# A change to a kernel

A Trainium2 kernel in raw Bass. Each change is traced through the code before it is run; then its result is given, and at the end why.

## The inputs

From the reference program:

~~~python
D_MODEL = 2048
BATCH = 1
SEQ = 512
DEPTH = 1
CHUNK = 64
Q_BLOCK = 128
HEAD_DIM = 128
N_FOX_HEADS = 8
N_SB_HEADS = 8
D_FOX = N_FOX_HEADS * HEAD_DIM
D_SB = N_SB_HEADS * HEAD_DIM
D_MIX = D_FOX + D_SB
D_IN = 4 * D_FOX + 3 * D_SB + N_FOX_HEADS
N_KEYS = 128
N_EXPERTS = N_KEYS * N_KEYS
PEER_HEADS = 8
PEER_TOPK = 16
PEER_DKEY = 256
PEER_HALF = PEER_DKEY // 2
PEER_TOK_BLOCK = 128
EPS = 1e-6
kernel_name = "fox_stickbreak_peer_hybrid_block"
_drawn_inputs = setup_inputs
def setup_inputs(seed: int = 0) -> dict:
    key = jax.random.key(seed)
    ks = jax.random.split(key, 14)
    f32 = jnp.float32
    nrm = lambda k, shape, scale: jax.random.normal(k, shape, f32) * scale
    return {
        "x": jax.random.normal(ks[0], (BATCH, SEQ, D_MODEL), f32),
        "attn_norm_g": 1.0 + nrm(ks[1], (DEPTH, D_MODEL), 0.02),
        "w_in": nrm(ks[2], (DEPTH, D_MODEL, D_IN), D_MODEL ** -0.5),
        "b_forget": 3.0 + nrm(ks[3], (DEPTH, N_FOX_HEADS), 0.5),
        "q_norm_g": 1.0 + nrm(ks[4], (DEPTH, HEAD_DIM), 0.02),
        "k_norm_g": 1.0 + nrm(ks[5], (DEPTH, HEAD_DIM), 0.02),
        "w_out": nrm(ks[6], (DEPTH, D_MIX, D_MODEL), D_MIX ** -0.5),
        "ffn_norm_g": 1.0 + nrm(ks[7], (DEPTH, D_MODEL), 0.02),
        "w_peer_q": nrm(ks[8], (DEPTH, D_MODEL, PEER_HEADS * PEER_DKEY), D_MODEL ** -0.5),
        "peer_sub_keys": nrm(ks[9], (DEPTH, PEER_HEADS, 2, N_KEYS, PEER_HALF), PEER_HALF ** -0.5),
        "peer_u": nrm(ks[10], (DEPTH, N_EXPERTS, D_MODEL), D_MODEL ** -0.5),
        "peer_v": nrm(ks[11], (DEPTH, N_EXPERTS, D_MODEL), PEER_HEADS ** -0.5),
    }
def setup_inputs(seed=0):
    import zlib
    import numpy as np
    out = dict(_drawn_inputs(seed))
    spreads = {}
    factors = {'q_norm_g': 7.606, 'k_norm_g': 6.608}
    for name, (base, spread) in spreads.items():
        noise = np.random.default_rng([zlib.crc32(name.encode()), seed]).standard_normal(out[name].shape)
        drawn = base * np.exp(spread * noise) if base else spread * noise
        out[name] = __import__('jax').numpy.asarray(drawn.astype(out[name].dtype))
    for name, factor in factors.items():
        out[name] = (out[name] * factor).astype(out[name].dtype)
    return out
~~~

## The kernel

This version passes the check below. Parts that the changes do not touch are left out, as marked.

~~~python
from contextlib import ExitStack
import concourse.bass as bass
from concourse import mybir
F32 = mybir.dt.float32
F32R = mybir.dt.float32r
BF16 = mybir.dt.bfloat16
U32 = mybir.dt.uint32
ALU = mybir.AluOpType
ACT = mybir.ActivationFunctionType
AX = mybir.AxisListType
P = 128
T = 512
D = 2048
TB = T // P
KC = D // P
HD = 128
NFOX = 8
NSB = 8
HEADS = NFOX + NSB
PH = 8
TOPK = 16
NKEYS = 128
# ... lines 23 to 41 stand in the diff
MASKED = -1.0e30
N_FOX = 1
N_SB = N_FOX + 4 * NFOX
N_OUT = N_SB + 3 * NSB
N_PQ = N_OUT + CH * (HEADS // 4)
N_PRO = N_PQ + 2 * PH
N_MAIN = N_PRO + GRP * LAG
# ... lines 49 to 55 stand in the diff
M_MAIN = M_PRO + GRP * LAG
ROW_BUFS = 3
TURN_AHEAD = 5
TAIL_SETS = [(0,)] + [(_r, _r + 1) for _r in range(1, LAG, 2)]
# ... lines 60 to 66 stand in the diff
GROUP_SLOTS = []
for _n in SLOT_COUNTS:
    _s = GROUP_SLOTS[-1].stop if GROUP_SLOTS else 0
    GROUP_SLOTS.append(range(_s, _s + _n))
assert GROUP_SLOTS[-1].stop == SLOTS and max(SLOT_COUNTS) <= GM
V_ORDER = [0, *range(LAG, NGRP), *range(1, LAG)]
def group_loads(r):
    return r + 1 + 1 + max(0, r - NMAIN)
# ... lines 75 to 81 left out
def build(nc, x, attn_g, w_in, b_forget, q_g, k_g, w_out, ffn_g, ffn_row, w_pq, sub_keys, u, v, u_rows,
          v_rows, out):
    ctx = ExitStack()
    with ctx:
        def sb(name, shape, dt=F32):
            return ctx.enter_context(nc.sbuf_tensor(name, shape, dt))
# ... lines 88 to 94 stand in the diff
        xl = sb("xl", [P, KC, T], F32R)
        raw = [sb(f"raw{s}", [P, D]) for s in range(2)]
        wh = [sb(f"wh{s}", [P, D], F32R) for s in range(2)]
        wl = [sb(f"wl{s}", [P, D], F32R) for s in range(2)]
        gh = sb("gh", [P, GRP * TD], F32R)
        gl = sb("gl", [P, GRP * TD], F32R)
# ... lines 101 to 108 left out
        stat = sb("stat", [P, 16])
        g_idx = sb("g_idx", [P, SLOTS], U32)
        g_wt = sb("g_wt", [P, SLOTS])
# ... lines 112 to 118 stand in the diff
        q_raw, k_raw, q_sq, k_sq, qn, kn, vT, gT, vtok = (at(512 * i, 512) for i in range(9))
        prob = at(4608, TRI)
        probT = at(4608 + TRI, TRI)
# ... lines 122 to 144 left out
        keysT = at(0, 2 * PH * NKEYS).rearrange("p (j n) -> p j n", n=NKEYS)
# ... lines 146 to 149 left out
        top_i = top_flat.bitcast(U32).rearrange("p (b h c k) -> p b h c k", b=TB, h=PH, c=2)
        idx_f = top_flat.rearrange("p (b h c k) -> p b h c k", b=TB, h=PH, c=2)
        best = at(6144, 512).rearrange("p (b h k) -> p b h k", b=TB, h=PH)
        weight = at(6144, 512).rearrange("p (r k) -> p r k", k=TOPK)
        pos_flat = at(6656, 512).bitcast(U32)
        pos = pos_flat.rearrange("p (b h k) -> p b h k", b=TB, h=PH)
# ... lines 156 to 167 stand in the diff
        h_grp = at(4096, GRP * TD)
        g_grp = at(4096 + GRP * TD, GRP * TD)
        banks = [ctx.enter_context(nc.psum_tensor(f"bank{b}", [P, 512], F32)) for b in range(8)]
        gemm_bank = [banks[4], banks[5]]
# ... lines 172 to 175 left out
        gate_groups = gate_dram.rearrange("c p (g n) -> g p c n", n=GRP * GT)
        act_groups = act_dram.rearrange("(g e) p t -> g p e t", e=GRP)
# ... lines 178 to 187 left out
        freed = [sem(f"gemm_freed{s}") for s in range(2)]
# ... lines 189 to 192 left out
        row_scaled = sem("row_scaled")
# ... lines 194 to 233 left out
        slots_done = sem("slots_done")
        slots_turned = sem("slots_turned")
        slotT_done = sem("slotT_done")
        hot_done = sem("hot_done")
        gate_done = sem("gate_done")
        gate_out = sem("gate_out")
# ... lines 240 to 243 left out
        w_gated = sem("w_gated")
        w_hi = sem("w_hi")
        w_lo = sem("w_lo")
        y_stored = sem("y_stored")
# ... lines 248 to 253 stand in the diff
        dots_act = sem("dots_act")
        coef_done = sem("coef_done")
# ... lines 256 to 258 left out
        def load(sp, k, src, i=0, stride=0):
            s = k % 2
            if isinstance(i, int) and k + stride * i < 2:
                pass
            else:
                sp.wait_ge(lo_done, k - 1 + stride * i)
            sp.dma_start(raw[s][:], src).then_inc(raw_loaded[s], 16)
# ... lines 266 to 276 left out
        def gemm(pe, k, m, i=0, stride=0, mstride=0, width=T, between=None):
            s, b = k % 2, m % 2
            w_h = wh[s][:].rearrange("p (c e) -> p c e", e=P)
            w_l = wl[s][:].rearrange("p (c e) -> p c e", e=P)
            pe.wait_ge(lo_done, k + 1 + stride * i)
            if not (isinstance(i, int) and m + mstride * i < 2):
                pe.wait_ge(freed[b], m // 2 + (mstride // 2) * i)
            dst = gemm_bank[b][:, 0:width]
            for c in range(KC):
                nc.tensor.matmul(dst, w_h[:, c], xh[:, c, 0:width], start=(c == 0), stop=False)
                nc.tensor.matmul(dst, w_h[:, c], xl[:, c, 0:width], start=False, stop=False)
                last = nc.tensor.matmul(dst, w_l[:, c], xh[:, c, 0:width], start=False,
                                        stop=(c == KC - 1))
                if c == KC - 1:
                    last.then_inc(unit_done, 1)
                if between is not None and c % 2 == 1:
                    between(c // 2)
# ... lines 294 to 311 left out
        def add_chunk(dve, k, done, c, set_, i=0, stride=0, dstride=0):
            for tb, bank in enumerate(set_):
# ... lines 314 to 319 left out
                nc.vector.tensor_tensor(dst, bank[:], dst, ALU.add).then_inc(chunk_out, 1)
        def hi_chunk(act, z, c):
            n = KC * z + c
            act.wait_ge(turned, n + 1)
            nc.scalar.activation(xh[:, c, :], TURN_BANKS[c % 6][:], ACT.Copy,
                                 scale=gains[:, z, c:c + 1]).then_inc(xh_done, 1)
# ... lines 326 to 331 left out
        def turn_chunk(pe, z, c):
# ... lines 333 to 335 left out
            for tb in range(TB):
                if c == 0:
                    pe.wait_ge(row_scaled, TB * z + tb + 1)
# ... lines 339 to 341 left out
        def norm_gemm(pe, k, m, z):
# ... lines 343 to 348 left out
            if m >= 2:
                pe.wait_ge(freed[b], m // 2)
# ... lines 351 to 359 left out
        def scale_rows(dve, z, tb):
            dve.wait_ge(inv_done, TB * z + tb + 1)
            nc.vector.tensor_scalar(rows[tb], acc[:, tb, :], stat[:, 8 + tb:9 + tb], None,
                                    ALU.mult).then_inc(row_scaled, 1)
# ... lines 364 to 373 left out
        def evacuated(eng, m, i=0, ms=0):
            eng.wait_ge(freed[m % 2], m // 2 + 1 + (ms // 2) * i)
# ... lines 376 to 384 left out
        def _(sp):
            for tb in range(TB):
                sp.dma_start(acc[:, tb, :], x[tb * P:(tb + 1) * P, :]).then_inc(x_loaded[tb], 16)
# ... lines 388 to 392 left out
            for n in range(3):
                load(sp, n, w_in[n])
            with sp.Fori(0, (N_OUT - 3) // 2) as i:
                for k in (3, 4):
                    load(sp, k, w_in[i * 2 + k], i, 2)
            load(sp, N_OUT, w_out[0])
            load(sp, N_OUT + 1, w_out[1])
            load(sp, N_OUT + 2, w_out[2])
            load(sp, N_OUT + 3, w_out[3])
            for tb in range(TB):
                sp.wait_ge(mix_lo, tb + 1)
                sp.dma_start(acc[:, tb, :], x[tb * P:(tb + 1) * P, :]).then_inc(x_loaded[tb], 16)
            sp.dma_start(x_tok, ffn_row.partition_broadcast(P)).then_inc(gain_loaded, 16)
            with sp.Fori(0, 6) as i:
                for k in (4, 5):
                    load(sp, N_OUT + k, w_out[i * 2 + k], i, 2)
            load(sp, N_PQ, w_pq[0])
# ... lines 410 to 416 stand in the diff
            load(sp, N_PRO + 1, u[1])
            def store_h(et, m, slot, i=0, ms=0):
                evacuated(sp, m, i, ms)
                sp.dma_start(act_dram[et], h_out[slot]).then_inc(h_stored[slot], 16)
            sp.sem_inc(gate_stored, 16)
            for s in range(2):
                sp.sem_inc(h_stored[s], 16)
            for k in range(N_PROUNITS - 1):
# ... lines 425 to 430 stand in the diff
                        sp.dma_start(gate_dram[q], gate_piece).then_inc(gate_stored, 16)
# ... lines 432 to 438 stand in the diff
            sp.wait_ge(gate_stored, 16 * NGC + 16)
            sp.wait_ge(choice_done, 1)
            load_acts(0)
            load_gates(V_ORDER[0])
            load(sp, N_MAIN + 1, u[N_PROUNITS + 1])
            for k in (N_PROUNITS - 2, N_PROUNITS - 1):
                store_h(k, M_PRO + k, k % 2)
            def main_sp(g, v_units, v_next, last):
                for k in range(8):
                    kk = k + 2
                    if kk < 4:
                        src = u[g * 4 + (GRP * LAG + kk)]
                    elif kk < 8:
                        src = v[v_units + (kk - 4)]
                    elif not last:
                        src = u[g * 4 + (GRP * (LAG + 1) + kk - 8)]
                    else:
                        src = v[v_next + (kk - 8)]
                    load(sp, N_MAIN + kk, src, g, 8)
                    if k == 2:
                        sp.wait_ge(w_gated, g * 4 + 4)
                        load_gates(g + LAG)
            main_sp(0, CH * V_ORDER[0], None, False)
            with sp.Fori(1, NMAIN - 1) as g:
                main_sp(g, g * 4 + CH * (LAG - 1), None, False)
            main_sp(NMAIN - 1, CH * V_ORDER[NMAIN - 1], CH * V_ORDER[NMAIN], True)
            def load_group(r):
                sp.wait_ge(w_lo, 4 * (NMAIN + r))
# ... lines 467 to 480 left out
            for c in range(CH):
                sp.wait_ge(chunk_out, 24 + 3 * (4 * (NMAIN + len(TAIL_SETS) - 1) + c + 1))
                sp.dma_start(out_t[:, 0:DB, c * 512:(c + 1) * 512],
                             acc[:, 0:DB, c * 512:(c + 1) * 512]).then_inc(y_stored, 16)
            sp.wait_ge(gather_used, 2 * SLOTS)
            sp.dma_start(out_t[:, DB, :], acc[:, DB, :]).then_inc(y_stored, 16)
            sp.wait_ge(y_stored, 16 * (CH + 1))
        @block.gpsimd
        def _(pool):
# ... lines 490 to 520 left out
            for q in (0, 64):
                nc.gpsimd.tensor_scalar(cr[q:q + PH], minus[q:q + PH], -1.0, None,
                                        ALU.mult).then_inc(decay_ready, 1)
            pool.wait_ge(decay_ready, 6)
            with pool.Fori(0, LO_DVE // 2) as i:
                split_lo(pool, 0, i, 2)
# ... lines 527 to 532 stand in the diff
            def gather(table, slot, n):
                if n >= ROW_BUFS:
                    pool.wait_ge(gather_used, n - ROW_BUFS + 1)
                nc.gpsimd.indirect_dma_start(
                    out=rows_g[n % ROW_BUFS], out_offset=None, in_=table,
                    in_offset=bass.IndirectOffsetOnAxis(ap=g_idx[:, slot:slot + 1], axis=0)
                ).then_inc(gathered[n % ROW_BUFS], 16)
            for r in range(len(GROUP_SLOTS)):
                for j, slot in enumerate(GROUP_SLOTS[r]):
                    gather(u_rows, slot, turn_of(r, j, False))
                for j, slot in enumerate(GROUP_SLOTS[r]):
                    gather(v_rows, slot, turn_of(r, j, True))
        @block.scalar
        def _(act):
            act.wait_ge(const_ready, 1)
            for tb in range(TB):
# ... lines 549 to 551 left out
                nc.scalar.activation(squares, acc[:, tb, :], ACT.Square,
                                     accum_out=stat[:, tb:tb + 1]).then_inc(sumsq_done, 1)
                act.wait_ge(sumsq_done, tb + 1)
                nc.scalar.activation(stat[:, 4 + tb:5 + tb], stat[:, tb:tb + 1], ACT.Sqrt,
                                     bias=eps[:, 0:1], scale=1.0 / D).then_inc(root_done, 1)
# ... lines 557 to 561 left out
            def forget_act():
# ... lines 563 to 565 left out
                nc.scalar.activation(ftmp, ftmp, ACT.Exp, scale=-1.0).then_inc(act_step, 1)
                act.wait_ge(act_step, 2)
                nc.scalar.activation(ftmp, ftmp, ACT.Ln, bias=ones[0:PH, 0:1]).then_inc(act_step, 1)
            def gate_act(p):
                act.wait_ge(unit_done, p * 4 + 5)
                wait_from(act, mixed_done, p)
                nc.scalar.activation(gT, gemm_bank[0][:], ACT.Exp, scale=-1.0).then_inc(freed[0], 1)
            def exp_act(p):
                wait_from(act, pt_done, p * 4)
                for i in range(TB):
                    act.wait_ge(nmax_done, p * 4 + i + 1)
                    nc.scalar.activation(fox_at(prob, i), banks[i][:, 0:(i + 1) * P], ACT.Exp,
                                         bias=fox_stat[:, i:i + 1],
                                         accum_out=fox_stat[:, 4 + i:5 + i]).then_inc(exp_done, 1)
            def square_act(h, c):
                act.wait_ge(freed[(1 + c) % 2], h * 2 + (1 + c) // 2 + 1)
                wait_from(act, qk_normed, h * 2)
                nc.scalar.activation([q_sq, k_sq][c], [q_raw, k_raw][c], ACT.Square).then_inc(sq_done, 1)
            def value_act(k, i=0, stride=0):
                act.wait_ge(unit_done, k + 1 + stride * i)
                nc.scalar.activation(vT, gemm_bank[k % 2][:], ACT.Copy).then_inc(freed[k % 2], 1)
            def rms_act(h):
                for c, buf in enumerate((q_sq, k_sq)):
                    act.wait_ge(ss_done, h * 2 + c + 1)
                    nc.scalar.activation(buf, banks[c][:], ACT.Sqrt, bias=eps[:, 0:1],
                                         scale=1.0 / HD).then_inc(rms_done, 1)
# ... lines 592 to 610 left out
            def query_act(k, i=0):
                act.wait_ge(unit_done, k + 1 + 6 * i)
                nc.scalar.activation(qn, gemm_bank[k % 2][:], ACT.Copy, scale=SCALE).then_inc(freed[k % 2], 1)
            def softplus_act(s):
# ... lines 615 to 619 left out
                nc.scalar.activation(prob, prob, ACT.Exp, scale=-1.0).then_inc(ln_step, 1)
# ... lines 621 to 655 left out
            def mix_split(k):
                act.wait_ge(mixed_done, 4 * k + 4)
                nc.scalar.activation(xh[:, 4 * k:4 * k + 4, :].rearrange("p a b -> p (a b)"),
                                     mixed[:, k * D:(k + 1) * D], ACT.Copy).then_inc(mix_hi, 1)
# ... lines 660 to 663 left out
            def chunk_squares(c):
                for tb in range(TB):
# ... lines 666 to 668 left out
                    nc.scalar.activation(squares[:, 512:1024], acc[:, tb, c * 512:(c + 1) * 512], ACT.Square,
                                         accum_out=part[:, tb, c:c + 1]).then_inc(sumsq_done, 1)
# ... lines 671 to 676 left out
            nc.scalar.activation(stat[:, 4:8], stat[:, 0:4], ACT.Sqrt, bias=eps[:, 0:1],
                                 scale=1.0 / D).then_inc(root_done, 1)
            for c in range(KC):
                hi_chunk(act, 1, c)
            def query_out(k, m, i=0):
                act.wait_ge(unit_done, k + 1 + 2 * i)
                nc.scalar.activation(qp[(m - M_PQ) % 2], gemm_bank[m % 2][:],
                                     ACT.Copy).then_inc(freed[m % 2], 1)
            def query_slot(j, i, first):
                if not first:
                    act.wait_ge(score_done, 2 * i + j - 1)
                query_out(N_PQ + j, M_PQ + j, i)
            split_hi(act, N_PQ + 1)
            query_slot(0, 0, True)
            split_hi(act, N_PQ + 2)
            query_slot(1, 0, True)
            with act.Fori(1, PH) as i:
                for j in (0, 1):
                    split_hi(act, N_PQ + j + 1, i, 2)
                    query_slot(j, i, False)
# ... lines 697 to 703 stand in the diff
                split_hi(act, N_PRO + k + 1)
# ... lines 705 to 710 stand in the diff
                            act.wait_ge(gate_stored, 16 * (b // 8 + 1))
                        act.wait_ge(gate_done, b + 3)
                        nc.scalar.activation(
                            gate_piece.rearrange("p (i t) -> p t i", t=GT)[:, 4 * (b % 8):4 * (b % 8) + 4],
                            GATE_BANKS[b % 4][:].rearrange("p (t i) -> p t i", t=4),
                            ACT.Copy).then_inc(gate_out, 1)
            k = N_PROUNITS - 1
            gelu_act(N_PRO + k, M_PRO + k, k % 2, k)
            def dots_gelu(r):
                ns = len(GROUP_SLOTS[r])
                act.wait_ge(gather_used, turn_of(r, 0, True))
                nc.scalar.activation(dots[:, 0:ns], dots[:, 0:ns], ACT.Gelu).then_inc(dots_act, 1)
            def tail_w_act(r):
# ... lines 724 to 726 left out
                for j in range(GRP):
                    act.wait_ge(w_gated, (NMAIN + r) * 4 + j + 1)
                    nc.scalar.activation(tail_weights(xh, r, j), h_grp[:, j * TD:(j + 1) * TD],
                                         ACT.Copy).then_inc(w_hi, 1)
            def main_act(g, last):
                for k in range(8):
                    if 1 <= k <= 4:
# ... lines 734 to 740 stand in the diff
                        act.wait_ge(w_gated, g * 4 + j + 1)
                        if j == 0:
                            act.wait_ge(unit_done, g * 8 + N_MAIN)
                        nc.scalar.activation(gh[:, j * TD:(j + 1) * TD], h_grp[:, j * TD:(j + 1) * TD],
# ... lines 745 to 750 left out
            for g in range(NMAIN):
                main_act(g, g == NMAIN - 1)
            for q, members in enumerate(TAIL_SETS):
                for i in range(CH * len(members)):
                    n = SET_START[q] + i
                    if n + 1 < GRP * LAG:
                        split_hi(act, N_TAIL + n + 1)
                    if i == (0 if q == 0 else 1) and 2 * q + 1 < LAG:
                        tail_w_act(2 * q + 1)
                    if i == (3 if q == 0 else 4) and 2 * q + 2 < LAG:
                        tail_w_act(2 * q + 2)
                    if i == (3 if q == 0 else 6):
                        dots_gelu(NMAIN + q)
        @block.vector
        def _(dve):
# ... lines 766 to 775 left out
            def copy_out(k, dst, i=0, stride=0):
                dve.wait_ge(unit_done, k + 1 + stride * i)
                nc.vector.tensor_copy(dst, gemm_bank[k % 2][:]).then_inc(freed[k % 2], 1)
# ... lines 779 to 783 left out
            def prob_dve(p):
# ... lines 785 to 788 left out
                for i in range(TB):
                    dve.wait_ge(rsum_inv, p * 4 + i + 1)
                    nc.vector.tensor_scalar(fox_at(prob, i), fox_at(prob, i), fox_stat[:, 8 + i:9 + i],
                                            None, ALU.mult).then_inc(prob_done, 1)
# ... lines 793 to 799 left out
            def gate_dve(p):
                dve.wait_ge(freed[0], p * 2 + 3)
                nc.vector.tensor_scalar(gT, gT, 1.0, None, ALU.add).then_inc(gate_step, 1)
# ... lines 803 to 806 left out
                nc.vector.tensor_tensor(mixed_at(p), banks[6][:], gT, ALU.mult).then_inc(mixed_done, 1)
            def decay_dve(h):
# ... lines 809 to 813 left out
                nc.vector.tensor_scalar(cr[96:96 + PH], csum, pick, None, ALU.mult).then_inc(c_ready, 1)
            def rms_dve(h):
# ... lines 816 to 818 left out
                for c, (buf, src, dst) in enumerate(((q_sq, q_raw, qn), (k_sq, k_raw, kn))):
                    dve.wait_ge(rinv_done, h * 2 + c + 1)
                    nc.vector.scalar_tensor_tensor(out=dst, in0=src, scalar=qk_gain[:, 2 - c:3 - c], in1=buf,
                                                   op0=ALU.mult, op1=ALU.mult).then_inc(qk_normed, 1)
            def fox_dve(h, p):
# ... lines 824 to 826 left out
                else:
                    dve.wait_ge(unit_done, 1)
                    nc.vector.tensor_scalar(flog, gemm_bank[0][0:PH, :], bf[:, 0:1], None,
                                            ALU.add).then_inc(freed[0], 1)
# ... lines 831 to 838 left out
                else:
# ... lines 840 to 844 left out
                    nc.vector.tensor_tensor_scan(csum, cr[0:PH].bitcast(F32), flog, 0.0, ALU.mult,
                                                 ALU.add).then_inc(csum_done, 1)
# ... lines 847 to 857 left out
            def softplus_dve(s):
                dve.wait_ge(ln_step, s * 2 + 2)
                for j in range(TB):
                    nc.vector.scalar_tensor_tensor(out=col_at(sp_, j), in0=banks[j][:, 0:(TB - j) * P],
                                                   scalar=0.0, in1=col_at(prob, j), op0=ALU.max,
                                                   op1=ALU.add).then_inc(sp_done, 1)
                    dve.wait_ge(sp_done, s * 8 + 2 * j + 1)
                    diag = col_at(sp_, j)[:, 0:P]
                    nc.vector.tensor_tensor(diag, diag, strict, ALU.mult).then_inc(sp_done, 1)
# ... lines 867 to 894 left out
            def mix_rest(k):
                dve.wait_ge(mix_hi, k + 1)
                nc.vector.tensor_tensor(xl[:, 4 * k:4 * k + 4, :].rearrange("p a b -> p (a b)"),
                                        mixed[:, k * D:(k + 1) * D],
# ... lines 899 to 907 left out
            with dve.Fori(0, 2) as w:
# ... lines 909 to 912 left out
            nc.vector.tensor_reduce(stat[:, 0:4], part, AX.X, ALU.add).then_inc(sumsq_total, 1)
# ... lines 914 to 916 left out
                scale_rows(dve, 1, tb)
            for c in range(KC):
# ... lines 919 to 924 stand in the diff
            picks = [0]
            def picked(ins):
                picks[0] += 1
# ... lines 928 to 950 left out
            def second_pick(h):
                for tb in range(TB):
                    last = nc.vector.tensor_tensor(
                        cand[:, tb].rearrange("p (a b) -> p a b", a=TOPK),
                        top_v[:, tb, h, 0, :].unsqueeze(2).broadcast_to([P, TOPK, TOPK]),
                        top_v[:, tb, h, 1, :].unsqueeze(1).broadcast_to([P, TOPK, TOPK]), ALU.add)
                picked(last)
                for r in range(2):
                    e = slice(8 * r, 8 * r + 8)
                    for tb in range(TB):
                        last = nc.vector.max(best[:, tb, h, e], cand[:, tb])
                    picked(last)
                    for tb in range(TB):
                        last = nc.vector.max_index(pos[:, tb, h, e], best[:, tb, h, e], cand[:, tb])
                    picked(last)
                    if r == 0:
                        for tb in range(TB):
                            last = nc.vector.match_replace(cand[:, tb], best[:, tb, h, e], cand[:, tb], LOWEST)
                        picked(last)
# ... lines 970 to 975 stand in the diff
                [P, TB * PH, TOPK]), ALU.subtract).then_inc(diff_done, 1)
            nc.vector.tensor_scalar(pos2[0], pos_flat, 4, None, ALU.logical_shift_right)
            nc.vector.tensor_scalar(pos2[1], pos_flat, 15, None, ALU.bitwise_and)
            picked(nc.vector.tensor_copy(top_flat, top_flat.bitcast(U32)))
            nc.vector.tensor_copy(pos2f[0], pos2[0])
            picked(nc.vector.tensor_copy(pos2f[1], pos2[1]))
            def lookup(t, c, half):
# ... lines 983 to 990 stand in the diff
                picked(nc.vector.tensor_tensor(
# ... lines 992 to 1000 stand in the diff
                                      ).then_inc(slotT_done, 1)
                dve.wait_ge(slotT_done, t + 1)
            def hot(b):
                turned_slots = slotT[b // 32 % 2]
                n0 = 4 * (b % 32)
                dve.wait_ge(gate_done, b + 1)
                nc.vector.tensor_tensor(
                    gh[:, (b % 2) * 512:(b % 2) * 512 + 512].rearrange("p (t n) -> p t n", t=4),
                    iota128[:].unsqueeze(1).broadcast_to([P, 4, NKEYS]),
                    turned_slots[:, 1, n0:n0 + 4].unsqueeze(2).broadcast_to([P, 4, NKEYS]), ALU.is_equal)
                for n in range(n0, n0 + 4):
                    last = nc.vector.tensor_scalar(hot_gate[b % 2][:, (n - n0) * P:(n - n0 + 1) * P], iota128[:],
                                                   turned_slots[:, 0, n:n + 1], turned_slots[:, 2, n:n + 1],
                                                   ALU.is_equal, ALU.mult)
                last.then_inc(hot_done, 1)
            def lo(k):
                dve.wait_ge(hi_done, k + 1)
# ... lines 1018 to 1029 stand in the diff
            picked(nc.vector.reciprocal(gsum[:, TB * PH:2 * TB * PH], gsum[:, 0:TB * PH]))
# ... lines 1031 to 1058 stand in the diff
            def gate_mult(g):
                dve.wait_ge(grp_loaded, 16 * group_loads(g))
                for j in range(GRP):
# ... lines 1062 to 1070 stand in the diff
                    nc.vector.tensor_tensor(lo_of(j), h_grp[:, j * TD:(j + 1) * TD], hi_of(j).bitcast(F32),
                                            ALU.subtract).then_inc(w_lo, 1)
            def dot(r, j):
# ... lines 1074 to 1076 left out
                nc.vector.tensor_tensor_reduce(out=rows_g[b], in0=rows_g[b], in1=x_tok, scale=1.0,
                                               scalar=0.0, op0=ALU.mult, op1=ALU.add,
                                               accum_out=dots[:, j:j + 1]).then_inc(gather_used, 1)
            def coefs(r):
# ... lines 1081 to 1083 left out
                nc.vector.tensor_tensor(dots[:, GM:GM + ns], dots[:, 0:ns], g_wt[:, slots_r.start:slots_r.stop],
                                        ALU.mult).then_inc(coef_done, 1)
            def add_row(r, j):
# ... lines 1087 to 1093 left out
                nc.vector.scalar_tensor_tensor(out=acc[:, DB, :], in0=rows_g[b],
                                               scalar=dots[:, GM + j:GM + j + 1], in1=acc[:, DB, :],
                                               op0=ALU.mult, op1=ALU.add).then_inc(gather_used, 1)
            dve.wait_ge(chosen_done, 1)
            dve.wait_ge(gwt_done, 1)
            def main_chunk(g, c):
                add_chunk(dve, N_MAIN + 8 * g + GRP + c, 12 + 8 * g + 2 * c, c, DENSE_BANKS[c % 2])
            def main_lo(g, k):
                lo(N_MAIN + 8 * g + k)
            def main_rest(g):
                gate_rest(g, lambda j: gh[:, j * TD:(j + 1) * TD], lambda j: gl[:, j * TD:(j + 1) * TD])
# ... lines 1105 to 1110 stand in the diff
                main_lo(g, 1)
                main_rest(g)
                if g:
# ... lines 1114 to 1208 left out
        def _(pe):
# ... lines 1210 to 1337 left out
            norm_gemm(pe, N_PQ, M_PQ, 1)
            gemm(pe, N_PQ + 1, M_PQ + 1)
            pe.wait_ge(keys_loaded, 16)
            for j in range(2):
                score_pe(j)
                gemm(pe, N_PQ + 2 + j, M_PQ + 2 + j)
            with pe.Fori(1, PH - 1) as i:
                for j in range(2):
                    score_pe(j, i)
                    gemm(pe, N_PQ + 2 + j, M_PQ + 2 + j, i, 2, 2)
# ... lines 1348 to 1365 stand in the diff
                                          hot_gate[b % 2][:, n * P:(n + 1) * P], start=True, stop=True)
                mm.then_inc(gate_done, 1)
# ... lines 1368 to 1380 stand in the diff
            turn_slots(1)
            with pe.Fori(turn_iters[0], turn_iters[1]) as i:
                gate_units(i)
            turn_slots(2)
# ... lines 1385 to 1398 stand in the diff
                            lambda e: gl[:, e * TD:(e + 1) * TD], g, 8, 4)
            for n, (q, c, r) in enumerate(TAIL_UNITS):
                members = TAIL_SETS[q]
                if c == 0:
                    pe.wait_ge(w_lo, 4 * (NMAIN + r + 1))
                d = 4 * (NMAIN + q) + c
# ... lines 1405 to 1407 left out
_INS = ["x", "attn_g", "w_in", "b_forget", "q_g", "k_g", "w_out", "ffn_g", "ffn_row", "w_pq",
        "sub_keys", "u", "v", "u_rows", "v_rows"]
def kernel(x, attn_norm_g, w_in, b_forget, q_norm_g, k_norm_g, w_out, ffn_norm_g, w_peer_q,
# ... lines 1411 to 1416 left out
    def units(w):
        return np.ascontiguousarray(w.reshape(KC, P, -1, P).transpose(2, 1, 0, 3)).reshape(-1, P, D)
# ... lines 1419 to 1456 left out
~~~

## The check

Each version is built for the chip and then run in the instruction-level simulator with its race detector on. The run must end, and the outputs must be finite and agree with the reference within bounds. A version can fail by a data race, a semaphore race, a deadlock, NaN or inf, wrong values, a read of memory that it has not written, or a refusal by the build. The simulator fills memory that was never written with NaN and refuses most reads of bytes that still belong to an earlier tile.

## Change 1, to the kernel above

~~~diff
--- before.py
+++ after.py
@@ -23,19 +23,27 @@
 GRP = 4
 NGRP = NKEYS // GRP
 CH = D // 512
-LAG = 11
+LAG = 17
 DB = TB - 1
 TD = DB * P
+PT = 32
+UT = TD - PT
+PQ = P // PT
 NMAIN = NGRP - LAG
 GT = 32
 NGC = TD // GT
+GATE_FROM = 16
+GATE_STEP = 2
+GATE_UNITS = DB * 32 // GATE_STEP
+GATE_PARTS = (2, 5)
+LOOK_ORDER = (2, 0, 1, 3)
+LOOK_AT = {1: GATE_FROM, 3: GATE_FROM + 29}
+TURN_AT = (9, GATE_FROM + 12, GATE_FROM + 28)
+GM = 6
 SLOTS = PH * TOPK
-GATE_FROM = 7
-GATE_STEP = 3
-GATE_UNITS = DB * 32 // GATE_STEP
-LOOK_AT = (None, GATE_FROM, GATE_FROM + 11, GATE_FROM + 22)
-TURN_AT = (GATE_FROM - 1, GATE_FROM + 8, GATE_FROM + 16)
-GM = 6
+PN = SLOTS // PQ
+DOT_UNITS = [8, 9, 10, 11, 12, 12, 13, 14, 15] + list(range(GATE_FROM + 4, GATE_FROM + 27))
+assert len(DOT_UNITS) == PN and UT % GT == 0
 EPS = 1e-6
 SCALE = float(HD) ** -0.5
 LOWEST = -3.0e38
@@ -49,7 +57,7 @@
 N_TAIL = N_MAIN + 2 * GRP * NMAIN
 N_END = N_TAIL + GRP * LAG
 N_PROUNITS = GRP * LAG
-LO_DVE = N_PRO + 3
+LO_DVE = N_PRO + 4
 assert GATE_STEP * GATE_UNITS == DB * 32 and GATE_FROM + GATE_UNITS < N_PROUNITS - 2
 M_PQ = N_OUT
 M_PRO = M_PQ + 2 * PH
@@ -60,7 +68,7 @@
 SET_START = [sum(CH * len(_q) for _q in TAIL_SETS[:_n]) for _n in range(len(TAIL_SETS))]
 TAIL_UNITS = [(_n, _c, _r) for _n, _q in enumerate(TAIL_SETS) for _c in range(CH) for _r in _q]
 assert LAG % 2 == 1 and len(TAIL_UNITS) == GRP * LAG
-SLOT_COUNTS = [GM - _r % 2 for _r in range(NMAIN)]
+SLOT_COUNTS = [GM - (_r % 5 == 4) for _r in range(NMAIN)]
 _rest = SLOTS - sum(SLOT_COUNTS) - 1
 SLOT_COUNTS += [1] + [_rest // (len(TAIL_SETS) - 1) + (_n < _rest % (len(TAIL_SETS) - 1))
                       for _n in range(len(TAIL_SETS) - 1)]
@@ -88,7 +96,8 @@
         def sem(name):
             return ctx.enter_context(nc.semaphore(name))
         gate_dram = nc.dram_tensor("gate_scratch", [NGC, P, NKEYS * GT], F32, kind="Internal").ap()
-        act_dram = nc.dram_tensor("act_scratch", [NKEYS, P, TD], F32, kind="Internal").ap()
+        act_dram = nc.dram_tensor("act_scratch", [NKEYS, P, UT], F32, kind="Internal").ap()
+        acc_dram = nc.dram_tensor("acc_scratch", [P, DB, D], F32, kind="Internal").ap()
         acc = sb("acc", [P, TB, D])
         mixed = acc[:].rearrange("p a b -> p (a b)")
         xh = sb("xh", [P, KC, T], F32R)
@@ -112,7 +121,9 @@
         arena = sb("arena", [P, 12432])
         def at(o, n, parts=P):
             return arena[0:parts, o:o + n]
-        rows = [at(D * tb, D) for tb in range(TB)]
+        rows = [at(D * o, D) for o in (0, 1, 3, 2)]
+        pair_x = acc[:, 0, :]
+        pair_rows = [acc[:, 1 + b, :] for b in range(2)]
         squares = at(11408, 1024).bitcast(BF16)
         part = at(12000, TB * CH).rearrange("p (t c) -> p t c", t=TB)
         x_tok = at(9616, D)
@@ -156,12 +167,16 @@
         cand = at(7168, 1024).rearrange("p (b n) -> p b n", b=TB)
         pos2 = [at(7168 + 512 * c, 512).bitcast(U32) for c in range(2)]
         pos2f = [at(7168 + 512 * c, 512) for c in range(2)]
-        slots = [at(4096 + 256 * q, 256).rearrange("p (a b) -> p a b", a=2) for q in range(2)]
-        slotT = [at(o, 384).rearrange("p (a b) -> p a b", a=3) for o in (4608, 8192)]
-        gsum = at(4992, 2 * TB * PH)
+        slots = [at(4096 + 256 * q, 256).rearrange("p (a b) -> p a b", a=2) for q in range(3)]
+        slots = [slots[0], slots[1], slots[2], slots[0]]
+        slotT = [at(o, 384).rearrange("p (a b) -> p a b", a=3) for o in (6656, 8192)]
+        gsum = at(4864, 2 * TB * PH)
+        p_idx = at(4928, PN).bitcast(U32)
+        p_dots = at(4960, PN)
+        p_h = at(4992, SLOTS)
         look = gl[:, 0:1024]
         gate_piece = at(0, NKEYS * GT)
-        h_out = [at(9616 + D, TD), at(9616 + D + TD, TD)]
+        h_out = [at(9616 + D, UT), at(9616 + D + UT, UT)]
         hot_gate = [at(8592, 512), at(8592 + 512, 512)]
         rows_g = [at(0, D), at(D, D), at(4096 + 2 * GRP * TD, D)]
         dots = at(9216, 2 * GM)
@@ -248,6 +263,16 @@
         xtok_done = sem("xtok_done")
         chosen_done = sem("chosen_done")
         choice_done = sem("choice_done")
+        acc_stored = sem("acc_stored")
+        acc_back = sem("acc_back")
+        pair_scaled = sem("pair_scaled")
+        pair_ready = sem("pair_ready")
+        pair_chosen = sem("pair_chosen")
+        pair_gathered = [sem(f"pair_gathered{b}") for b in range(2)]
+        pair_used = sem("pair_used")
+        pair_act = sem("pair_act")
+        pair_step = sem("pair_step")
+        pair_done = sem("pair_done")
         gwt_done = sem("gwt_done")
         gathered = [sem(f"gathered{b}") for b in range(3)]
         gather_used = sem("gather_used")
@@ -410,7 +435,15 @@
             load(sp, N_PQ + 1, w_pq[1])
             sp.wait_ge(xl_done, 32)
             sp.dma_start(keysT, sub_keys).then_inc(keys_loaded, 16)
-            with sp.Fori(0, (2 * PH - 2) // 2) as i:
+            sp.wait_ge(row_scaled, 2 * TB)
+            sp.dma_start(acc_dram, acc[:, 0:DB, :]).then_inc(acc_stored, 16)
+            load(sp, N_PQ + 2, w_pq[2])
+            sp.wait_ge(acc_stored, 16)
+            sp.wait_ge(pair_scaled, 1)
+            for q in range(PQ):
+                sp.dma_start(pair_x[q * PT:(q + 1) * PT], rows[DB - 1][P - PT:P]).then_inc(pair_ready, 16)
+            load(sp, N_PQ + 3, w_pq[3])
+            with sp.Fori(1, (2 * PH - 2) // 2) as i:
                 for k in (2, 3):
                     load(sp, N_PQ + k, w_pq[i * 2 + k], i, 2)
             load(sp, N_PRO, u[0])
@@ -425,6 +458,9 @@
                 load(sp, N_PRO + k + 2, u[k + 2])
                 if k:
                     store_h(k - 1, M_PRO + k - 1, (k - 1) % 2)
+                if k == DOT_UNITS[-1] + 2:
+                    sp.wait_ge(pair_used, PN)
+                    sp.dma_start(acc[:, 0:DB, :], acc_dram).then_inc(acc_back, 16)
                 for q in range(NGC):
                     if k == GATE_FROM + 1 + (8 * q + 7) // GATE_STEP:
                         sp.wait_ge(gate_out, 8 * q + 8 + len(GATE_BANKS))
@@ -432,7 +468,7 @@
             def load_acts(r):
                 for s in range(2):
                     sp.wait_ge(h_stored[s], V_ORDER[r] * 32 + 48)
-                sp.dma_start(h_grp.rearrange("p (e t) -> p e t", e=GRP),
+                sp.dma_start(h_grp.rearrange("p (e t) -> p e t", e=GRP)[:, :, 0:UT],
                              act_groups[V_ORDER[r]]).then_inc(grp_loaded, 16)
             def load_gates(group):
                 sp.dma_start(g_grp.rearrange("p (c n) -> p c n", c=NGC), gate_groups[group]).then_inc(grp_loaded, 16)
@@ -527,6 +563,15 @@
                 split_lo(pool, 1, i, 2)
             if LO_DVE % 2:
                 split_lo(pool, LO_DVE - 1)
+            pool.wait_ge(acc_stored, 16)
+            pool.wait_ge(pair_chosen, PQ)
+            for j in range(PN):
+                if j >= 2:
+                    pool.wait_ge(pair_used, j - 1)
+                nc.gpsimd.indirect_dma_start(
+                    out=pair_rows[j % 2], out_offset=None, in_=u_rows,
+                    in_offset=bass.IndirectOffsetOnAxis(ap=p_idx[:, j:j + 1], axis=0)
+                ).then_inc(pair_gathered[j % 2], 16)
             pool.wait_ge(gate_stored, 16 * NGC + 16)
             pool.wait_ge(choice_done, 1)
             pool.wait_ge(chosen_done, 1)
@@ -697,7 +742,7 @@
             def gelu_act(k, m, slot, et, i=0, ks=0, ets=0):
                 act.wait_ge(unit_done, k + 1 + ks * i)
                 act.wait_ge(h_stored[slot], 16 + 8 * (et - slot) + 8 * ets * i)
-                nc.scalar.activation(h_out[slot], gemm_bank[m % 2][:, 0:TD], ACT.Gelu).then_inc(freed[m % 2], 1)
+                nc.scalar.activation(h_out[slot], gemm_bank[m % 2][:, 0:UT], ACT.Gelu).then_inc(freed[m % 2], 1)
             for k in range(N_PROUNITS):
                 if k:
                     gelu_act(N_PRO + k - 1, M_PRO + k - 1, (k - 1) % 2, k - 1)
@@ -705,6 +750,9 @@
                 if k == 3:
                     act.wait_ge(diff_done, 1)
                     nc.scalar.activation(weight, weight, ACT.Exp).then_inc(gexp_done, 1)
+                if k == DOT_UNITS[-1] + 1:
+                    act.wait_ge(pair_used, PN)
+                    nc.scalar.activation(p_dots, p_dots, ACT.Gelu).then_inc(pair_act, 1)
                 if GATE_FROM < k <= GATE_FROM + GATE_UNITS:
                     for b in range(GATE_STEP * (k - 1 - GATE_FROM), GATE_STEP * (k - GATE_FROM)):
                         if b % 8 == 0:
@@ -734,7 +782,7 @@
                         j = k - 1
                         act.wait_ge(unit_done, g * 8 + (N_MAIN + k))
                         act.wait_ge(w_lo, g * 4 + (j + 1))
-                        nc.scalar.activation(h_grp[:, j * TD:(j + 1) * TD], gemm_bank[(M_MAIN + j) % 2][:, 0:TD],
+                        nc.scalar.activation(h_grp[:, j * TD:j * TD + UT], gemm_bank[(M_MAIN + j) % 2][:, 0:UT],
                                              ACT.Gelu).then_inc(freed[(M_MAIN + j) % 2], 1)
                     split_hi(act, N_MAIN + k + 1, g, 8)
                     for j in range(GRP) if k == 0 else ():
@@ -919,6 +967,8 @@
                 lo_chunk(dve, 1, c)
             dve.wait_ge(gain_loaded, 16)
             dve.wait_ge(row_scaled, 2 * TB)
+            nc.vector.tensor_tensor(rows[DB - 1][P - PT:P], rows[DB - 1][P - PT:P], x_tok[P - PT:P],
+                                    ALU.mult).then_inc(pair_scaled, 1)
             nc.vector.tensor_tensor(x_tok, rows[DB], x_tok, ALU.mult).then_inc(xtok_done, 1)
             nc.vector.memset(stat[:, 13:14], 0.0).then_inc(gate_out, len(GATE_BANKS))
             nc.vector.memset(stat[:, 14:15], 0.0).then_inc(gate_done, 2)
@@ -970,6 +1020,8 @@
             for h in range(PH):
                 first_pick(2 * h)
                 first_pick(2 * h + 1)
+                if h == 0:
+                    dve.wait_ge(pair_ready, 16 * PQ)
                 second_pick(h)
             picked(nc.vector.tensor_copy(gsum[:, 0:TB * PH], weight[:, :, 0]))
             nc.vector.tensor_tensor(weight, weight, gsum[:, 0:TB * PH].unsqueeze(2).broadcast_to(
@@ -983,8 +1035,8 @@
                 s0 = t * P + 64 * half
                 look3 = look.rearrange("p (s j) -> p s j", j=TOPK)
                 look4 = look.rearrange("p (h k j) -> p h k j", h=PH // 2, k=TOPK)
-                if t >= 2:
-                    dve.wait_ge(slots_turned, t - 1)
+                if t == DB:
+                    dve.wait_ge(slots_turned, 1)
                 picked(nc.vector.tensor_tensor(
                     look3, pos2f[c][:, s0:s0 + 64].unsqueeze(2).broadcast_to([P, 64, TOPK]),
                     iota16[:].unsqueeze(1).broadcast_to([P, 64, TOPK]), ALU.is_equal))
@@ -992,9 +1044,9 @@
                     look4, look4.bitcast(F32),
                     idx_f[:, t, 4 * half:4 * half + 4, c, :].unsqueeze(2).broadcast_to([P, PH // 2, TOPK, TOPK]),
                     ALU.mult))
-                nc.vector.tensor_reduce(slots[t % 2][:, c, 64 * half:64 * half + 64], look3.bitcast(F32), AX.X,
+                nc.vector.tensor_reduce(slots[t][:, c, 64 * half:64 * half + 64], look3.bitcast(F32), AX.X,
                                         ALU.add).then_inc(slots_done, 1)
-                dve.wait_ge(slots_done, 4 * t + 2 * c + half + 1)
+                dve.wait_ge(slots_done, 4 * LOOK_ORDER.index(t) + 2 * c + half + 1)
             def take_slots(t):
                 dve.wait_ge(slots_turned, t + 1)
                 nc.vector.tensor_copy(slotT[t % 2].rearrange("p a b -> p (a b)"), banks[0][:, 0:3 * P]
@@ -1018,12 +1070,38 @@
                 nc.vector.tensor_tensor(wl[k % 2][:], raw[k % 2][:], wh[k % 2][:].bitcast(F32),
                                         ALU.subtract).then_inc(lo_done, 1)
             dve.wait_ge(lo_done, LO_DVE)
-            lo(N_PRO + 3)
+            def pair_index():
+                chosen = slots[DB - 1][P - PT:P]
+                for q in range(PQ):
+                    nc.vector.scalar_tensor_tensor(
+                        out=p_idx[q * PT:(q + 1) * PT], in0=chosen[:, 0, q * PN:(q + 1) * PN], scalar=float(NKEYS),
+                        in1=chosen[:, 1, q * PN:(q + 1) * PN], op0=ALU.mult, op1=ALU.add).then_inc(pair_chosen, 1)
+            def pair_dot(j):
+                dve.wait_ge(pair_gathered[j % 2], 16 * (j // 2 + 1))
+                nc.vector.tensor_tensor_reduce(out=pair_rows[j % 2], in0=pair_rows[j % 2], in1=pair_x, scale=1.0,
+                                               scalar=0.0, op0=ALU.mult, op1=ALU.add,
+                                               accum_out=p_dots[:, j:j + 1]).then_inc(pair_used, 1)
+            def pair_weights():
+                dve.wait_ge(pair_act, 1)
+                for q in range(PQ):
+                    nc.vector.tensor_copy(p_h[P - PT:P, q * PN:(q + 1) * PN],
+                                          p_dots[q * PT:(q + 1) * PT]).then_inc(pair_step, 1)
+                dve.wait_ge(pair_step, PQ)
+                mine = best[P - PT:P, DB - 1].rearrange("p h k -> p (h k)")
+                nc.vector.tensor_tensor(mine, mine, p_h[P - PT:P], ALU.mult).then_inc(pair_done, 1)
+            lookup(2, 0, 0)
+            lookup(2, 0, 1)
+            lo(N_PRO + 4)
+            lookup(2, 1, 0)
+            lo(N_PRO + 5)
+            lookup(2, 1, 1)
+            pair_index()
+            lo(N_PRO + 6)
             lookup(0, 0, 0)
-            lo(N_PRO + 4)
             lookup(0, 0, 1)
+            lo(N_PRO + 7)
             lookup(0, 1, 0)
-            lo(N_PRO + 5)
+            lo(N_PRO + 8)
             lookup(0, 1, 1)
             dve.wait_ge(gexp_done, 1)
             picked(nc.vector.tensor_reduce(gsum[:, 0:TB * PH], weight, AX.X, ALU.add))
@@ -1031,28 +1109,37 @@
             picked(nc.vector.tensor_tensor(weight, weight, gsum[:, TB * PH:2 * TB * PH].unsqueeze(2).broadcast_to(
                 [P, TB * PH, TOPK]), ALU.mult))
             nc.vector.tensor_copy(g_wt[:].rearrange("p (h k) -> p h k", h=PH), best[:, DB]).then_inc(gwt_done, 1)
-            lo(N_PRO + 6)
-            take_slots(0)
-            lo(N_PRO + GATE_FROM)
+            dve.wait_ge(pair_ready, 16 * PQ)
+            for k in range(8, GATE_FROM):
+                lo(N_PRO + k + 1)
+                if k == TURN_AT[0]:
+                    take_slots(0)
+                for j, at_unit in enumerate(DOT_UNITS):
+                    if at_unit == k:
+                        pair_dot(j)
             hot(0)
             hot(1)
             for k in range(GATE_FROM, N_PROUNITS):
                 ahead = GATE_STEP * (k - GATE_FROM) + 2
                 lo(N_PRO + k + 1)
-                for b in (ahead, ahead + 1):
-                    if b < DB * 32:
-                        hot(b)
-                for t in range(1, TB):
+                if ahead < DB * 32:
+                    hot(ahead)
+                for t in (1, DB):
                     if LOOK_AT[t] <= k < LOOK_AT[t] + 4:
                         lookup(t, (k - LOOK_AT[t]) // 2, (k - LOOK_AT[t]) % 2)
-                if ahead + 2 < DB * 32:
-                    hot(ahead + 2)
+                for j, at_unit in enumerate(DOT_UNITS):
+                    if at_unit == k:
+                        pair_dot(j)
+                if k == DOT_UNITS[-1] + 1:
+                    pair_weights()
+                if ahead + 1 < DB * 32:
+                    hot(ahead + 1)
                 for t in range(1, DB):
                     if k == TURN_AT[t]:
                         take_slots(t)
                 if k == LOOK_AT[DB] + 4:
-                    nc.vector.scalar_tensor_tensor(out=g_idx[:], in0=slots[DB % 2][:, 0, :], scalar=float(NKEYS),
-                                                   in1=slots[DB % 2][:, 1, :], op0=ALU.mult,
+                    nc.vector.scalar_tensor_tensor(out=g_idx[:], in0=slots[DB][:, 0, :], scalar=float(NKEYS),
+                                                   in1=slots[DB][:, 1, :], op0=ALU.mult,
                                                    op1=ALU.add).then_inc(chosen_done, 1)
                 if k == GATE_FROM + GATE_UNITS:
                     nc.vector.memset(stat[:, 15:16], 0.0).then_inc(choice_done, 1)
@@ -1062,9 +1149,10 @@
                     if 1 <= g <= NMAIN:
                         evacuated(dve, M_MAIN + GRP * (g - 1) + j)
                     mine = h_grp[:, j * TD:(j + 1) * TD].rearrange("p (c t) -> p c t", c=NGC)
-                    nc.vector.tensor_tensor(
-                        mine, mine, g_grp.rearrange("p (c e t) -> p c e t", c=NGC, e=GRP)[:, :, j, :],
-                        ALU.mult).then_inc(w_gated, 1)
+                    gates = g_grp.rearrange("p (c e t) -> p c e t", c=NGC, e=GRP)[:, :, j, :]
+                    nc.vector.tensor_copy(mine[:, UT // GT:NGC], gates[:, UT // GT:NGC])
+                    nc.vector.tensor_tensor(mine[:, 0:UT // GT], mine[:, 0:UT // GT], gates[:, 0:UT // GT],
+                                            ALU.mult).then_inc(w_gated, 1)
             def gate_rest(g, hi_of, lo_of):
                 for j in range(GRP):
                     dve.wait_ge(w_hi, g * 4 + j + 1)
@@ -1105,6 +1193,7 @@
             def tail_rest(r):
                 gate_rest(NMAIN + r, lambda j: tail_weights(xh, r, j), lambda j: tail_weights(xl, r, j))
             gate_mult(0)
+            dve.wait_ge(acc_back, 16)
             for g in range(NMAIN):
                 if g:
                     main_chunk(g - 1, 3)
@@ -1348,18 +1437,20 @@
             score_pe(0, PH - 1)
             score_pe(1, PH - 1)
             def turn_slots(t):
-                pe.wait_ge(slots_done, 4 * t + 4)
+                pe.wait_ge(slots_done, 4 * LOOK_ORDER.index(t) + 4)
                 if t:
                     pe.wait_ge(slotT_done, t)
                 else:
                     pe.wait_ge(gwt_done, 1)
-                for a, src in enumerate((slots[t % 2][:, 0, :], slots[t % 2][:, 1, :],
+                if t == DB - 1:
+                    pe.wait_ge(pair_done, 1)
+                for a, src in enumerate((slots[t][:, 0, :], slots[t][:, 1, :],
                                          best[:, t].rearrange("p h k -> p (h k)"))):
                     mm = nc.tensor.transpose(banks[0][:, a * P:(a + 1) * P], src, ident[:])
                 mm.then_inc(slots_turned, 1)
             def gate_batch(b, i):
-                pe.wait_ge(hot_done, i * 12 + b + 1)
-                pe.wait_ge(gate_out, i * 12 + b + 1)
+                pe.wait_ge(hot_done, i * (4 * GATE_STEP) + b + 1)
+                pe.wait_ge(gate_out, i * (4 * GATE_STEP) + b + 1)
                 for n in range(4):
                     mm = nc.tensor.matmul(GATE_BANKS[b % 4][:, n * P:(n + 1) * P],
                                           gh[:, (b % 2) * 512 + n * P:(b % 2) * 512 + (n + 1) * P].bitcast(F32),
@@ -1368,13 +1459,13 @@
             for k in range(GATE_FROM):
                 if k == TURN_AT[0]:
                     turn_slots(0)
-                gemm(pe, N_PRO + k, M_PRO + k, width=TD)
+                gemm(pe, N_PRO + k, M_PRO + k, width=UT)
             def gate_units(i):
                 for r in range(4):
                     def between(part):
-                        if part in (2, 4, 6):
-                            gate_batch(GATE_STEP * r + part // 2 - 1, i)
-                    gemm(pe, N_PRO + GATE_FROM + r, M_PRO + GATE_FROM + r, i, 4, 4, TD, between)
+                        if part in GATE_PARTS:
+                            gate_batch(GATE_STEP * r + GATE_PARTS.index(part), i)
+                    gemm(pe, N_PRO + GATE_FROM + r, M_PRO + GATE_FROM + r, i, 4, 4, UT, between)
             turn_iters = [(TURN_AT[t] - GATE_FROM) // 4 for t in (1, 2)]
             with pe.Fori(0, turn_iters[0]) as i:
                 gate_units(i)
@@ -1385,14 +1476,14 @@
             with pe.Fori(turn_iters[1], GATE_UNITS // 4) as i:
                 gate_units(i)
             for k in range(GATE_FROM + GATE_UNITS, N_PROUNITS):
-                gemm(pe, N_PRO + k, M_PRO + k, width=TD)
+                gemm(pe, N_PRO + k, M_PRO + k, width=UT)
             pe.wait_ge(gate_out, DB * 32 + len(GATE_BANKS))
             def v_chunk(k, d, c, a_hi, a_lo, i, stride, dstride):
                 chunk_unit(pe, k, DENSE_BANKS[c % 2], True, True, a_hi, a_lo,
                            lambda tb: pe.wait_ge(chunk_out, 19 + 3 * d + tb + 3 * dstride * i), i, stride)
             with pe.Fori(0, NMAIN) as g:
                 for k in range(GRP):
-                    gemm(pe, N_MAIN + k, M_MAIN + k, g, 8, 4, TD)
+                    gemm(pe, N_MAIN + k, M_MAIN + k, g, 8, 4, UT)
                 pe.wait_ge(w_lo, g * 4 + 4)
                 for c in range(CH):
                     v_chunk(N_MAIN + GRP + c, c, c, lambda e: gh[:, e * TD:(e + 1) * TD],
~~~

### Trace

1. The diff in order.
- Constants: LAG 17, NMAIN 15, UT 352, GATE_FROM 16, GATE_STEP 2, GATE_UNITS 48; LOOK_ORDER, TURN_AT (9, 28, 44), 32 DOT_UNITS, LO_DVE N_PRO+4, SLOT_COUNTS.
- DRAM: `act_scratch` narrowed to UT, new `acc_scratch`.
- Arena: `rows` order, `pair_x`/`pair_rows` in `acc`, three `slots` regions, `slotT[0]` at 6656, `gsum`, `p_idx`, `p_dots`, `p_h`, `h_out`.
- Twelve semaphores (`pair_gathered` is two).
- SP: acc saved, pair rows replicated, acc restored, load loop starts at 1, `load_acts` narrowed.
- Pool: 32 gathers.
- ACT: UT gelus, one Gelu on `p_dots`.
- DVE: pair scaling, index, dots, weights; lookup order; gate schedule; `gate_mult` copy; `acc_back` wait.
- PE: turn waits, batch strides, widths.

2. Counts. DOT_UNITS holds 9 + 23 = 32 = PN, and 352 % 32 = 0. GATE_FROM+GATE_UNITS = 64 < 66. SLOT_COUNTS: 90-3 = 87 in main, then 1, then 40 over 8 sets, so 5 each; the sum is 128. N_PRO is 89 and LO_DVE 93, odd: Pool's Fori splits 0..91 and `split_lo(pool, LO_DVE - 1)` splits 92. DVE waits `lo_done` 93 and begins with `lo(N_PRO + 4)` = 93. Units 93..97 come before the k loop, 98..105 in k=8..15, 106 at k=16: none missing.

3. Arena. Slots fill 4096..4864, gsum 4864..4928, p_idx ..4960, p_dots ..4992, p_h ..5120. `slotT[0]` 6656..7040 lies in `pos_flat`, last read when `pos2` is made, before `take_slots(0)`. It lies in g_grp as well; `load_gates(V_ORDER[0])` waits `choice_done`, set at k=64 after hot(95) at k=62. `h_out` ends at 11664+704 = 12368 < 12432. top_v and top_flat have hidden offsets.

4. Does anything overwrite rows[2] (6144..8192) before the replication? `best`, `pos` and `cand` lie there. DVE waits `pair_ready` 64 before `second_pick(0)`, the first printed writer. The four copies share one semaphore, but the wait is for their whole sum. first_pick's body is left out.

5. Is the in-place scaling of rows[2][96:128] safe against PE's transposes? It follows sixteen `lo_chunk(dve, 1, c)`; hi_chunk waits `turned`, while lo_chunk's own wait is left out. SP already relies on `xl_done` 32 when loading keysT over rows[0]. The gain in `x_tok[96:128]` is read before the next DVE instruction overwrites it; VectorE is strict FIFO per the Trainium skill's TensorE page. Both inputs start at partition 96.

6. acc as scratch. SP waits `row_scaled` 8, meaning all `scale_rows` reads are finished, stores acc[:,0:3], waits `acc_stored`, then writes pair_x. Pool waits `acc_stored` before touching pair_rows. Restore: SP at k=44 waits `pair_used` 32, and DVE waits `acc_back` 16 before the first `main_chunk`. Acc[:,3] is never borrowed.

7. Can SP's new waits lock? Pair scaling needs unit 73 loaded and turned, which precedes them. `load(N_PQ+2)` waits `lo_done` 74, Pool's work. DVE stalls in `second_pick(0)` only for SP's copies, and SP needs nothing later from DVE. The loop then continues from i=1, k=2, that is w_pq[4].

8. Pair ring. Gather j≥2 waits `pair_used` j-1, so dot j-2 is done. Gather 31 waits 30, so dot 29 is done, same buffer. Dot 31 waits `pair_gathered[1]` 16*16 = 256, exactly sixteen gathers. Each buffer has its own semaphore and only one gather in flight.

9. Index. lookup(2,1,1) waits `slots_done` 0+2+1+1 = 4 before `pair_index` reads. Outputs go to quadrants q from inputs both starting at 96. p_idx[32q+t, j] is token 96+t, slot 32q+j; pair_x repeats the tokens by q; p_h takes the values back to column 32q+j. The mapping agrees. `p_h` is written and read on 96..127 only.

10. Lookups: orders 0,1,2,3 for t=2,0,1,3 give thresholds 4, 8, 12, 16, matching PE's `4 * LOOK_ORDER.index(t) + 4`. Only slots[0] is reused, by t=3, after `slots_turned` 1. t=1 and t=2 own their regions, so the lost wait is unneeded.

11. First turn. PE at k=9 needs `slots_done` 8 and `gwt_done`. DVE reaches gwt after lo(N_PRO+8), whose hi split comes at ACT k=7, needing unit 6 only. ACT k=3 splits N_PRO+4 before waiting `diff_done`. No cycle.

12. Gate batches. Unit 16+r+4i runs 8i+2r and 8i+2r+1 at parts 2 and 5; stride 8 preserves b%4 and b%2. At k=16, hot(2) waits gate_done 3: batch 0, which needs hot(0). Middle, k=28: hot(26) needs batch 24 in PE unit 28, after turn_slots(1), which waits `slots_done` 12 from k=19 and `slotT_done` 1. hot(32) runs at k=31, after take_slots(1).

13. Does k=43 cycle? ACT first evacuates unit 42 and splits N_PRO+44, then waits `pair_used` 32 from DVE k=42. DVE k=43: hot(56) needs batch 54, needing gate_out 55 = 4 + 51 copies, reached at ACT k=42 (copies 50, 51). Then pair_weights waits ACT's Gelu. PE unit 43 needs nothing newer than hot(55). PE before unit 44 waits `pair_done`, set at k=43. take_slots(2) follows at k=44; hot(64) is at k=47. Last batch 95 is copied at ACT k=64, and SP's q=11 store is at k = 17+47 = 64, inside range(67).

14. Gate stores: ACT's b=48 at k=41 waits gate_stored 112; SP k=40 supplies q=5 after gate_out 52, reached by copies at ACT k=40. SP's extra wait at k=44 concerns dots already past.

15. Narrow activations. h_grp columns 352..383 are no longer loaded. `nc.vector.tensor_copy(mine[:, UT // GT:NGC], ...)` writes them ahead of the `w_gated` increment, from chunk 11, whose gates already carry gelu(dot) through `mine` in best[:,2]. Against earlier readers: for 1≤g≤15 `evacuated` follows a Gelu that waited `w_lo`; tail loads wait `w_lo` 4*(NMAIN+r). The copy has no increment, but the next FIFO instruction does.

16. Ranges: u reaches 56+68+3 = 127; load_gates reaches 31 = V_ORDER[15]; the h_stored threshold 32G+48 equals sixteen plus two stores per slot per group. Tail distribution of five slots per set and tail_weights' storage for 17 groups are in left-out lines.

17. Forecast: no printed line fails. The riskiest new access is the DMA read of rows[2] beside picks over the same bytes, closed by `dve.wait_ge(pair_ready, 16 * PQ)` before `second_pick`. Remaining doubt is hidden first_pick scratch and tail code. A pass is expected.

Verdict before the run: it passes the check (chance of passing: 80 in 100).

### Result

The version failed with a data race.

~~~text
RaceCondition: Single-core race (core 0)
WRITE(arena) without proper synchronization with prior op READ(arena) which is DVE instruction #426, but this WRITE is only synchronized with DVE instructions through #419.
Prior Instruction I-5004 : DVE TensorTensor wait:S[row_scaled]>=8 out=[dt.float32@arena_set+1199616:[[12432, 32], [1, 2048]]] in=[dt.float32@arena_set+1199616:[[12432, 32], [1, 2048]], dt.float32@arena_set+1203088:[[12432, 32], [1, 2048]]] op=AluOpType.mult  update:S[pair_scaled]++1
Current Instruction I-5005 : DVE TensorTensor out=[dt.float32@arena_set+9616:[[12432, 128], [1, 2048]]] in=[dt.float32@arena_set+4096:[[12432, 128], [1, 2048]], dt.float32@arena_set+9616:[[12432, 128], [1, 2048]]] op=AluOpType.mult  update:S[xtok_done]++1
~~~

## Trying a fix

The prior instruction I-5004 is the new gain multiply. Its arena offset 1203088 is 96*12432 + 9616, so it reads `x_tok[P - PT:P]`. I-5005 writes all of `x_tok` at 9616 with no wait. It is synchronized only through DVE #419, while the read is #426. Step 5 of the trace took queue order for enough, but one DVE instruction starting after another does not order their memory accesses. The added multiply set this off, so I-5005 must wait for `pair_scaled` 1. The new `rows` order brings a similar gap: I-5005 now reads `rows[DB]` at 4096 instead of 6144, and `first_pick` likely writes its results there before any DVE wait that proves this read has finished. A wait for `xtok_done` right after the read closes that too.

~~~diff
--- before.py
+++ after.py
@@ -970,5 +970,7 @@
             nc.vector.tensor_tensor(rows[DB - 1][P - PT:P], rows[DB - 1][P - PT:P], x_tok[P - PT:P],
                                     ALU.mult).then_inc(pair_scaled, 1)
+            dve.wait_ge(pair_scaled, 1)
             nc.vector.tensor_tensor(x_tok, rows[DB], x_tok, ALU.mult).then_inc(xtok_done, 1)
+            dve.wait_ge(xtok_done, 1)
             nc.vector.memset(stat[:, 13:14], 0.0).then_inc(gate_out, len(GATE_BANKS))
             nc.vector.memset(stat[:, 14:15], 0.0).then_inc(gate_done, 2)
~~~

`pair_scaled` reaches 1 only when I-5004 has finished its read, so the write of `x_tok` is ordered after it. Both waits count increments of DVE instructions already issued, so neither can lock, and no count or space changes. The remaining risk is in left-out lines: `first_pick` scratch over `rows[2]` while SP copies it, or tail code for the larger LAG. The printed picks, dots, lookups and turns all have waits of their own, so a pass is more likely than not. Chance of passing: 77 in 100.

The patched version passed the check.

The run confirms that this race is gone and that no other shows; the patched version was not run on a chip. The `pair_scaled` wait cures the fault. The `xtok_done` wait, a guess at `first_pick`'s left-out lines, was not tested alone, so the run does not show whether it is needed. The forecast's "printed picks" with "waits of their own" is unproven: `picked`'s body after `picks[0] += 1` is left out.

## Why change 1 failed

The deciding rule comes from the message: a DVE write needs an observed completion of an earlier DVE read of the same bytes. Before the change, no printed DVE instruction read `x_tok` between its load and its multiply, and `gain_loaded` covered the DMA that filled it.

On a chip (not run) the Trainium skill's held-instruction model on its VectorE page decides. I-5004's first SBUF input starts in quadrant 3 and I-5005's in quadrant 0, so I-5005 is held until every earlier Vector instruction has finished. By that model only the checker objects. The skill calls this a model that no vendor document describes; the wait makes the order explicit.

The trace in hindsight. Step 5 went wrong. It named the exact pair and closed it with "VectorE is strict FIFO". The diff showed two adjacent instructions with `x_tok[P - PT:P]` as input of one and `x_tok` as output of the next, and no `wait_ge` between. The kernel's own habit, such as `dve.wait_ge(sp_done, s * 8 + 2 * j + 1)` between dependent DVE operations, pointed to the need for one. The FIFO statement itself stands on the TensorE and PSUM pages. The VectorE page warns that a next op which is not held can start earlier; step 5 never tested the held condition, the argument that would have supported the chip but not the checker.

Step 1 counts twelve new semaphores; the hunk creates eleven, with `pair_gathered` counted as two. Step 17's forecast fell with step 5: the riskiest new access was not the DMA read of `rows[2]`, and the patched version left that read's ordering as it was and passed.

To carry over. When a change inserts a DVE instruction that reads a buffer which a later DVE instruction writes, look for a semaphore wait or an explicit drain before the write that proves, directly or through other waits, that the read has finished; queue order does not satisfy this race detector, even where the held-instruction model would order them on the chip.
